# A change to a kernel

A Trainium2 kernel in Tile. Each change is traced through the code before it is run; then its result is given, and at the end why.

## The inputs

From the reference program:

~~~python
D_MODEL = 1024
BATCH = 1
SEQ = 512
DEPTH = 2
GRID_W = 64
NA_HEADS = 8
NA_HEAD_DIM = 64
NA_WIDTH = NA_HEADS * NA_HEAD_DIM
NA_ROWS = 8
NA_COLS = 16
Q_BLOCK_COLS = 16
KEY_BAND_COLS = Q_BLOCK_COLS + NA_COLS
N_COL_BLOCKS = GRID_W // Q_BLOCK_COLS
F_GROUPS = 4
F_GROUP_DIM = 128
F_WIDTH = F_GROUPS * F_GROUP_DIM
IN_COLS = 3 * NA_WIDTH + F_WIDTH + 2 * D_MODEL
D_FF = 2816
RMS_EPS = 1e-6
kernel_name = "hybrid_na_fnet_macaron_encoder"
_drawn_inputs = setup_inputs
def setup_inputs(seed: int = 0) -> dict:
    key = jax.random.key(seed)
    ks = jax.random.split(key, 20)
    L, D, F = DEPTH, D_MODEL, D_FF
    def w(k, shape, fan_in, mult=1.0):
        return jax.random.normal(k, shape, jnp.float32) * (mult * fan_in ** -0.5)
    def gain(k, shape):
        return 1.0 + 0.05 * jax.random.normal(k, shape, jnp.float32)
    return {
        "x": jax.random.normal(ks[0], (BATCH, SEQ, D), jnp.float32),
        "ffn1_norm": gain(ks[1], (L, D)),
        "ffn1_w_in": w(ks[2], (L, D, 2 * F), D),
        "ffn1_w_out": w(ks[3], (L, F, D), F),
        "mix_norm": gain(ks[4], (L, D)),
        "mix_w_in": w(ks[5], (L, D, IN_COLS), D),
        "mix_gate_bias": 0.1 * jax.random.normal(ks[6], (L, 2, D), jnp.float32),
        "na_rpb": 0.5 * jax.random.normal(ks[7], (L, NA_HEADS, 2 * NA_ROWS - 1, 2 * NA_COLS - 1), jnp.float32),
        "na_w_out": w(ks[8], (L, NA_WIDTH, D), NA_WIDTH),
        "f_w_out": w(ks[9], (L, F_WIDTH, D), F_WIDTH),
        "mix_w_o": w(ks[10], (L, D, D), D),
        "ffn2_norm": gain(ks[11], (L, D)),
        "ffn2_w_in": w(ks[12], (L, D, 2 * F), D),
        "ffn2_w_out": w(ks[13], (L, F, D), F),
        "final_norm": gain(ks[14], (D,)),
    }
def setup_inputs(seed=0):
    import zlib
    import numpy as np
    out = dict(_drawn_inputs(seed))
    spreads = {}
    factors = {'mix_gate_bias': 2.792}
    for name, (base, spread) in spreads.items():
        noise = np.random.default_rng([zlib.crc32(name.encode()), seed]).standard_normal(out[name].shape)
        drawn = base * np.exp(spread * noise) if base else spread * noise
        out[name] = __import__('jax').numpy.asarray(drawn.astype(out[name].dtype))
    for name, factor in factors.items():
        out[name] = (out[name] * factor).astype(out[name].dtype)
    return out
~~~

## The kernel

This version passes the check below. Parts that the changes do not touch are left out, as marked.

~~~python
from contextlib import ExitStack, nullcontext
import numpy as np
import concourse.bass as bass
import concourse.tile as tile
from concourse import mybir
from concourse._compat import with_exitstack
F32 = mybir.dt.float32
F32R = mybir.dt.float32r
BF16 = mybir.dt.bfloat16
I32 = mybir.dt.int32
AF = mybir.ActivationFunctionType
ALU = mybir.AluOpType
AX = mybir.AxisListType
P = 128
D = 1024
T = 512
# ... lines 17 to 22 left out
NH, DH = 8, 64
EPS = 1e-6
NEG = -1.0e30
WARM = 9
AHEAD = 2
# ... lines 28 to 77 left out
):
    nc = tc.nc
    V, S, G, PE = nc.vector, nc.scalar, nc.gpsimd, nc.tensor
    cp = ctx.enter_context(tc.tile_pool(name="cp", bufs=1))
    sp = ctx.enter_context(tc.tile_pool(name="sp", bufs=1))
    np_ = ctx.enter_context(tc.tile_pool(name="np", bufs=1))
    wp = ctx.enter_context(tc.tile_pool(name="wp", bufs=1))
# ... lines 85 to 88 left out
    def nm(s):
        uid[0] += 1
        return f"{s}_{uid[0]}"
    def slot(dt=F32, s="k", shape=(4, 256)):
        return kp.tile([P, *shape], dt, tag="k", name=nm(s), bufs=23)
    def hilo(s):
        t = slot(F32R, s, (2, T))
        return t[:, 0, :], t[:, 1, :]
    def bank(s="ps"):
        return pp.tile([P, T], F32, tag="ps", name=nm(s))
# ... lines 99 to 112 left out
    class Raw:
        def __init__(self, key, n=1024, plus=None):
            self.key, self.n, self.plus, self.t = key, n, plus, None
# ... lines 116 to 123 left out
    class Item:
        def __init__(self, raw, add=None, neg=False, stage=0, parts=1, pieces=1, then=None):
            self.raw, self.add, self.neg, self.stage, self.parts = raw, add, neg, stage, parts
            self.pieces, self.then = pieces, then
# ... lines 128 to 135 left out
        def prep(self, nxt):
            n = self.raw.n
            hi = wp.tile([P, 1024], F32R, tag="whi", name=nm("whi"), bufs=3)[:, 0:n]
            lo = wp.tile([P, 1024], F32R, tag="wlo", name=nm("wlo"), bufs=3)[:, 0:n]
            t = self.raw.t
            self.summed()
            if self.neg:
                S.activation(hi, t, AF.Copy, scale=-1.0)
                self.last = V.scalar_tensor_tensor(lo, t, -1.0, hi.bitcast(F32), ALU.mult, ALU.subtract)
            else:
                for c in range(0, n, n // self.parts):
                    cs = slice(c, c + n // self.parts)
                    S.activation(hi[:, cs], t[:, cs], AF.Copy)
                    if nxt:
                        nxt.summed()
                    self.last = V.tensor_tensor(lo[:, cs], t[:, cs], hi[:, cs].bitcast(F32), ALU.subtract)
            if self.then:
                G.dma_start(out=t, in_=wst[GRAN_AT[self.then]][:, 0:n], accum_op=ALU.add)
            self.out = (hi, lo)
# ... lines 155 to 216 left out
    class Stream:
        def __init__(self):
            self.items = stage_items()
            self.pos = self.loaded = self.prepped = 0
            self.stage = 0
            self.depth = FETCH
# ... lines 223 to 227 left out
        def prep(self, to):
            n = len(self.items)
            while self.prepped < min(to, n) and self.items[self.prepped].stage <= self.stage:
                self.fetch(self.prepped + self.depth)
                ahead = self.items[self.prepped + 1 : min(self.prepped + 2, self.loaded)]
                self.items[self.prepped].prep(ahead[0] if ahead else None)
                self.prepped += 1
# ... lines 235 to 239 left out
        def next(self, ahead=AHEAD):
            self.prep(self.pos + 1 + ahead)
            it = self.items[self.pos]
            self.pos += 1
            return it.out
    ws = Stream()
    raw_pool = [None]
    def mm3(ps, lh, ll, rh, rl, start, stop, again=False):
        PE.matmul(ps, lh, rh, start=start, stop=False, skip_group_check=again)
        PE.matmul(ps, lh, rl, start=False, stop=False, skip_group_check=again)
        PE.matmul(ps, ll, rh, start=False, stop=stop, skip_group_check=again)
    def split(hi, lo, src, scale=None):
        if scale is None:
            S.activation(hi, src, AF.Copy)
            V.tensor_tensor(lo, src, hi.bitcast(F32), ALU.subtract)
            return
        S.activation(hi, src, AF.Copy, scale=scale)
        V.scalar_tensor_tensor(lo, src, scale, hi.bitcast(F32), ALU.mult, ALU.subtract)
    def small(s, n=8):
        return sp.tile([P, 8], F32, tag=s, name=nm(s), bufs=2)[:, 0:n]
# ... lines 260 to 268 left out
    class Norm:
        def __init__(self, idx):
            self.idx = idx
            self.mix = idx % 3 == 1
            self.ssq = small("ssq")
            self.inv = {}
            self.raw = {}
            self.due = []
            self.h = [None, None]
            self.l = [None, None]
# ... lines 279 to 326 left out
        def inverse(self, tb, e, f):
            b = self.ssq[:, 4 + tb : 5 + tb]
            q, mh, r, t = small("sq", 1), small("mh", 1), small("inv", 1), small("rt", 1)
            self.inv[tb] = r
            S.activation(q, b, AF.Sqrt, scale=1.0 / D, bias=e)
            yield
            V.tensor_scalar(mh, b, -0.5 / D, f, ALU.mult, ALU.add)
            V.reciprocal(r, q)
            yield
            V.tensor_scalar(t, r, r, mh, ALU.mult, ALU.mult)
            V.tensor_scalar(r, t, 1.5, r, ALU.add, ALU.mult)
            yield
        def inverses(self, a):
            ms, q, r, t = small("ms", 2), small("sq", 2), small("r", 2), small("rt", 2)
            for b in range(2):
                self.inv[a + b] = r[:, b : b + 1]
            V.tensor_tensor(ms, self.ssq[:, a : a + 2], self.ssq[:, 4 + a : 6 + a], ALU.add)
            yield
            V.tensor_scalar(ms, ms, 1.0 / D, EPS, ALU.mult, ALU.add)
            S.activation(q, ms, AF.Sqrt)
            yield
            V.reciprocal(r, q)
            yield
            V.tensor_tensor(t, r, r, ALU.mult)
            yield
            V.scalar_tensor_tensor(t, t, -0.5, ms, ALU.mult, ALU.mult)
            yield
            V.scalar_tensor_tensor(r, t, 1.5, r, ALU.add, ALU.mult)
            yield
# ... lines 356 to 381 left out
        def spread(self, R):
# ... lines 383 to 385 left out
            src = bass.AP(tensor=row.tensor, offset=row.offset, ap=[[0, P], [1, T]])
            G.dma_start(out=R, in_=src)
    def late_low(parts, again=False):
        for ps, lh, ll, rh, _, start, _ in parts:
            PE.matmul(ps, lh, rh, start=start, stop=False, skip_group_check=again)
            PE.matmul(ps, ll, rh, start=False, stop=False, skip_group_check=again)
        for ps, lh, _, _, rl, _, stop in parts:
            PE.matmul(ps, lh, rl, start=False, stop=stop, skip_group_check=again)
    def product(ps, acts, kts, start, stop=True, again=False, hook=None, by_block=False, ahead=AHEAD):
        h, l, off = acts
        n = (len(kts) + 1) // 2
        def granule(i, w, b):
            res = []
# ... lines 399 to 420 left out
    def product_T(ps, acts, start):
        h, l, off = acts
        c = slice(off, off + 256)
        wh, wl = ws.next()
        for part in range(2):
            for m in range(2):
                to = ps[:, m * 256 : (m + 1) * 256]
                for k in range(4):
# ... lines 429 to 431 left out
                    else:
                        one = start and m == 0 and k == 0
                        PE.matmul(to, wh[:, z], h[:, k, c], start=one, stop=False, skip_group_check=True)
                        PE.matmul(to, wh[:, z], l[:, k, c], start=False, stop=False, skip_group_check=True)
# ... lines 436 to 438 left out
    def parts(src, s):
        h, l = slot(F32R, s + "h"), slot(F32R, s + "l")
        split(h, l, src)
        return h, l, 0
    K4 = list(range(4))
    def snap(ps):
        t = slot(F32, "sn", (2, T))
        for b in range(2):
            S.activation(t[:, b, :], ps[b], AF.Copy)
        return t
    def less(ps, t):
        for b in range(2):
            res = V.tensor_tensor(t[:, b, :], ps[b], t[:, b, :], ALU.subtract)
        return res
    def combos(norm, t4):
# ... lines 454 to 459 left out
        def combine(m):
            p, a, b, op = {
                5: ((0, 0), (0, 0), (0, 1), ALU.subtract),
                7: ((0, 1), (0, 1), (1, 1), ALU.subtract),
                6: ((0, 0), (1, 1), (0, 0), ALU.add),
                4: ((1, 0), (1, 0), (0, 0), ALU.subtract),
# ... lines 466 to 468 left out
            if m != 4 or not t4:
                acts[m] = (slot(F32R, f"t{m}h"), slot(F32R, f"t{m}l"), 0)
            h, l, _ = acts[m]
            S.activation(h, raw[p], AF.Copy)
            yield
            V.tensor_tensor(l, raw[p], h.bitcast(F32), ALU.subtract)
            yield
        return acts, combine
    def stage_ffn(norm, nxt, late):
        hx, lx = norm.h, norm.l
        at = {}
        def at_tile(h, j, c):
            if (h, j, c) not in at:
                at[h, j, c] = slot(F32, "at")
            return at[h, j, c]
        def to_at(a, j, f0, n):
            for q in range(0, n, 2):
                tr = bank("tr").rearrange("p (a b) -> p a b", a=2)
                for k in range(2):
                    for b in range(2):
                        PE.transpose(tr[:, k, b * P : (b + 1) * P], a[:, b, (q + k) * P : (q + k + 1) * P], ident)
                places = [PLACE[f0 + q + k] for k in range(2)]
                h, c, i = places[0]
                if places[1] == (h, c, i + 1):
                    S.activation(at_tile(h, j, c)[:, i : i + 2, :], tr, AF.Copy)
                else:
                    for k, (h, c, i) in enumerate(places):
                        S.activation(at_tile(h, j, c)[:, i, :], tr[:, k, :], AF.Copy)
# ... lines 497 to 500 left out
        def plain(kt, w, kk, js):
            wh, wl = w
            c = slice(kk * T, (kk + 1) * T)
            i, k = divmod(kt, 4)
            parts = []
            for j in js:
                for b in range(2):
                    t = slice((2 * j + b) * P, (2 * j + b + 1) * P)
                    parts.append((pcl[j][b], hx[i][:, k, t], lx[i][:, k, t], wh[:, c], wl[:, c], kt == 0, kt == DT - 1))
# ... lines 510 to 514 left out
        if first:
            for g in range(2):
                w = ws.next()
                for kk in range(2):
                    plain(2 * g + kk, w, kk, (0, 1))
            w2 = [ws.next(), ws.next()]
# ... lines 521 to 524 left out
            with tc.manual_schedule(engines={mybir.EngineType.DVE, mybir.EngineType.Activation}):
                b11, b12, b21, b22 = raw[0, 0], raw[0, 1], raw[1, 0], raw[1, 1]
                V.tensor_tensor(b11, b11, b12, ALU.subtract)
                V.tensor_tensor(b12, b12, b22, ALU.subtract)
# ... lines 529 to 533 left out
                V.tensor_tensor(b21, b21, b22, ALU.subtract)
                acts[6] = parts(b22, "t2")
                ws.prep(ws.pos + 3)
                norm.squares(0, 1)
                norm.squares(1, 1)
                split(*t4, b21)
        late_at = []
        def plain_out():
            for j in range(2):
                th = slot(F32, "th", (2, 256))
                for b in range(2):
                    c = 2 * j + b
                    S.activation(th[:, b, :], pcl[j][b][:, 0:256], AF.Tanh, scale=norm.rh[:, c : c + 1])
# ... lines 547 to 551 left out
                late_at.append((th, j, 0, 2))
        def settle_at():
            while late_at:
                to_at(*late_at.pop(0))
        def gate(g, j):
            th = slot(F32, "th", (2, T))
            for b in range(2):
                c = 2 * j + b
                S.activation(th[:, b, :], g[:, b, :], AF.Tanh, scale=norm.rh[:, c : c + 1])
# ... lines 561 to 568 left out
        def hl(src, c, s):
            n = len(CHUNK[0][c])
            h, l = slot(F32R, s + "h"), slot(F32R, s + "l")
            split(h[:, 0:n, :], l[:, 0:n, :], src)
# ... lines 573 to 576 left out
        def update(ps, i, j, sign, bs=(0, 1)):
# ... lines 578 to 581 left out
        for c in range(3):
            steps.append((1, c, lambda c=c: part(0, 0, c)))
        for c in range(3):
            steps.append((2, c, lambda c=c: part(1, 0, c)))
        for c in range(3):
            steps.append((5, c, lambda c=c: comb(part(0, 0, c), part(0, 0, c), part(0, 1, c), ALU.subtract)))
            steps.append((6, c, lambda c=c: comb(part(0, 0, c), part(0, 0, c), part(1, 1, c), ALU.add)))
            steps.append((7, c, lambda c=c: comb(part(0, 1, c), part(0, 1, c), part(1, 1, c), ALU.subtract)))
            steps.append((3, c, lambda c=c: part(1, 1, c)))
        for c in range(3):
            steps.append((4, c, lambda c=c: comb(part(1, 0, c), part(1, 0, c), part(0, 0, c), ALU.subtract)))
# ... lines 593 to 610 left out
        def half_gate(g, j):
            r = R[:, j * 256 : (j + 1) * 256].unsqueeze(1).to_broadcast([P, 2, 256])
            th = slot(F32, "th", (2, 256))
            V.tensor_tensor(g, g, r, ALU.mult)
            S.activation(th, g, AF.Tanh, scale=0.5)
# ... lines 616 to 620 left out
        def first_block():
            f0 = 2
            def snap_T(ps):
                t = slot(F32, "sn", (2, 256))
                S.activation(t, ps.rearrange("p (m t) -> p m t", m=2), AF.Copy)
                return t
            def less_T(ps, t):
                V.tensor_tensor(t, ps.rearrange("p (m t) -> p m t", m=2), t, ALU.subtract)
# ... lines 629 to 632 left out
            if len(norm.due) == 2:
                norm.quad(*norm.due.pop(0))
# ... lines 635 to 639 left out
            sb = snap(pb)
# ... lines 641 to 660 left out
            less(pa, sb)
# ... lines 662 to 666 left out
            times(z2, [sb[:, 0, :], sb[:, 1, :]], 1)
# ... lines 668 to 675 left out
            late_at.extend([(z2, 1, f0, 4), (z1, 0, f0, 4)])
        if not first:
            R = slot(F32, "R", (2, T))[:, 0, :]
            first_block()
        for jb in range(0 if first else 1, NB):
            f0 = 2 + 4 * jb
            if first and jb == 0:
                with tc.manual_schedule(engines={mybir.EngineType.DVE, mybir.EngineType.Activation}):
# ... lines 684 to 692 left out
                    sb = snap(pb)
                    norm.rstd()
            else:
                pa, pb, s1, sb = two(jb)
# ... lines 697 to 706 left out
            less(pa, sb)
# ... lines 708 to 710 left out
            times(z2, [sb[:, 0, :], sb[:, 1, :]], 1)
# ... lines 712 to 716 left out
            late_at += [(z2, 1, f0, 4), (z1, 0, f0, 4)]
        if late or nxt.mix:
            tc.keep_in_program_order(S.activation(small("sq", 1), ones, AF.Sqrt))
        ps = {}
        for i, (m, c, _) in enumerate(steps):
# ... lines 722 to 727 left out
            if m == 4 and c == 0 and nxt.mix:
                make(i + 2)
                ws.finish_stage()
                swap_pools(1)
            product(
                ps[key], made.pop(i), list(range(len(CHUNK[0][c]))), c == 0 and m in (1, 2, 3, 5, 7), c == 2,
# ... lines 734 to 737 left out
            if m == 4 and c == 0 and not late:
                with tc.manual_schedule(engines={mybir.EngineType.DVE, mybir.EngineType.Activation}):
# ... lines 740 to 750 left out
            if m == 4 and c == 0 and late:
                gf[0] = slot(F32, "gf", (D,))
# ... lines 753 to 774 left out
            elif late:
                with (
                    tc.issue_after(ws.items[-1].last.ins),
                    tc.manual_schedule(engines={mybir.EngineType.DVE, mybir.EngineType.Activation}),
                ):
                    ready = nxt.inverses(2)
                    next(ready)
                    gained(2, 0)
                    next(ready)
# ... lines 784 to 786 left out
                    scaled(nxt, 2)
                    update(ps[7], 1, 0, 1, (0,))
                    nxt.squares(1, 0, (0,))
                    root = [nxt.inverse(b, *nxt.terms(b)) for b in range(2)]
                    next(root[0])
                    gained(3, 0)
                    gained(3, 1)
                    scaled(nxt, 3)
                    update(ps[7], 1, 0, 1, (1,))
                    nxt.squares(1, 0, (1,))
                    next(root[1])
                    next(root[0])
                    gained(0, 0)
                    next(root[0])
                    gained(0, 1)
                    scaled(nxt, 0)
                    next(root[1])
                    next(root[1])
# ... lines 805 to 816 left out
    def gained(tb, i):
        if tb not in ob:
            ob[tb] = slot(F32, "o", (D,))
        o_, v, g, _ = half(tb, i)
        V.tensor_tensor(o_, v, g, ALU.mult)
    def scaled(norm, tb):
        o_, _, _, to = half(tb)
        S.activation(o_, o_, AF.Copy, scale=norm.inv[tb])
        nc.sync.dma_start(out=to, in_=o_)
    def whole(norm, tb, i):
        if tb not in ob:
            ob[tb] = slot(F32, "o", (D,))
        o_, v, g, to = half(tb, i)
        V.scalar_tensor_tensor(o_, v, norm.inv[tb], g, ALU.mult, ALU.mult)
        nc.sync.dma_start(out=to, in_=o_)
    def stage_mixer(l, norm, nxt):
# ... lines 833 to 839 stand in the diff
        xs = [(norm.h[i][:, k, :], norm.l[i][:, k, :]) for i in range(2) for k in range(4)]
        G.dma_start(out=ch, in_=chan)
        dfs, rots = [], []
        def constants():
            for _ in range(2):
                dfs.append(hilo("dft"))
            rt = slot(F32, "rot", (2, T))
            for hl in range(2):
                for c in range(2):
                    tc.keep_in_program_order(G.dma_start(out=dfs[c][hl], in_=dft[hl, c]))
# ... lines 850 to 858 stand in the diff
            def out():
                t = tmp(s="q")
                V.tensor_tensor(t, ps, R, ALU.mult)
                hi, lo = hilo("q")
                if scale is None:
                    S.activation(hi, t, AF.Copy)
                else:
                    S.activation(hi, t, AF.Copy, scale=scale)
                def rest():
                    if scale is None:
                        V.tensor_tensor(lo, t, hi.bitcast(F32), ALU.subtract)
                    else:
                        V.scalar_tensor_tensor(lo, t, scale, hi.bitcast(F32), ALU.mult, ALU.subtract)
                    return hi, lo
                return rest
            return out
# ... lines 875 to 881 stand in the diff
                        next(steps[m])
                step(5)
                def t1():
                    step(5, 2)
                    norm.squares(1, 0)
                pa = pair("A")
                product(pa, acts[1], K4, True, hook=t1)
                root = norm.rstd_steps()
                next(root)
                ws.items[ws.prepped + 1].summed()
                next(root)
                norm.spread(R)
                ws.prep(ws.pos + 3)
                low10 = norm.quad_high(*norm.due.pop(0))
                s1 = snap(pa)
                norm.low01()
                step(6, 2)
                pb = pair("B")
                product(pb, acts[5], K4, True, hook=low10)
                sb = snap(pb)
                S.activation(small("sq", 1), ones, AF.Exp)
                step(6)
                q0 = proj_T(DH**-0.5)
                step(7, 2)
                product(pa, acts[6], K4, False, again=True, hook=lambda: step(7))
                s2 = snap(pa)
                k0 = proj_T(None)
# ... lines 909 to 914 left out
                q1 = proj_T(DH**-0.5)
# ... lines 916 to 921 left out
                uh, ul = slot(F32R, "uh", (2, T)), slot(F32R, "ul", (2, T))
                S.activation(uh, s2, AF.Copy)
                q[1] = q1()
                norm.flip()
                product(pa, acts[7], K4, False, again=True, hook=lambda: V.tensor_tensor(ul, s2, uh.bitcast(F32), ALU.subtract))
                constants()
                S.activation(mir, mirror, AF.Copy)
                flipped = []
                for c in range(2):
                    pm = bank()
                    PE.matmul(pm, mir, uh[:, 1 - c, :], start=True, stop=False)
                    PE.matmul(pm, mir, ul[:, 1 - c, :], start=False, stop=True)
                    t = tmp(s="uf")
                    S.activation(t, pm, AF.Copy, scale=norm.rflip[:, c : c + 1])
                    flipped.append(t)
                less(pa, sb)
                k1 = proj_T(None)
                us, rest = [[], []], []
                for c in range(2):
                    for op in (ALU.add, ALU.subtract):
                        w = tmp(s="ue")
                        V.scalar_tensor_tensor(w, s1[:, c, :], norm.r[:, c : c + 1], flipped[c], ALU.mult, op)
                        hi, lo = hilo("u")
                        S.activation(hi, w, AF.Copy)
                        us[c].append((hi, lo))
                        rest.append((lo, w, hi))
# ... lines 948 to 969 stand in the diff
            for par in range(2):
                cs = slice(par * 256, (par + 1) * 256)
                for c in range(2):
# ... lines 973 to 1009 stand in the diff
                res = mp.tile([P, 3, 256], F32, tag="bm", name=nm("bm"), bufs=4)
                nc.sync.dma_start(out=res, in_=bias_in[(l * NH + 2 * hp + e)])
                bms[hp].append(res)
        def att_scores(i):
            hp, pr = divmod(i, 2)
            (qh, ql), (kh, kl) = q[hp], k[hp]
            ps = [bank(), bank()]
            for jj in range(2):
                j = 2 * pr + jj
                ks = slice(BAND[j] * 64, BAND[j] * 64 + 256)
                qs = slice(j * P, (j + 1) * P)
                for i, (a, b) in enumerate(((qh, kh), (qh, kl), (ql, kh))):
                    for e in range(2):
                        r = slice(64 * e, 64 * e + 64)
                        PE.matmul(
# ... lines 1025 to 1055 stand in the diff
                for e in range(2):
                    for c in range(2):
                        PE.transpose(
# ... lines 1059 to 1064 stand in the diff
                res.append((hi, lo))
            return res
        def att_out(i, p_):
            hp, pr = divmod(i, 2)
            po = bank()
            hs = slice(hp * P, (hp + 1) * P)
            for jj in range(2):
                ph, pl = p_[jj]
                for c in range(2):
                    vh, vl = vch[BAND[2 * pr + jj] + 2 * c]
                    cs = slice(c * 256, (c + 1) * 256)
                    mm3(po[:, jj * 256 : jj * 256 + 256], vh[:, hs], vl[:, hs], ph[:, cs], pl[:, cs], c == 0, c == 1)
            pv = po.rearrange("p (a e q) -> p a e q", a=2, e=2)
            oh, ol = [z[:, pr * 256 : pr * 256 + 256].rearrange("p (a q) -> p a q", a=2) for z in o[hp]]
# ... lines 1079 to 1085 stand in the diff
                att_out(i, pt_.pop(i))
        def att_next(hp):
            if hp:
                for i in (2 * hp - 2, 2 * hp - 1):
                    pt_[i] = att_trans(sc.pop(i))
            if hp < 4:
                ps = [att_scores(i) for i in (2 * hp, 2 * hp + 1)]
                for i, p in zip((2 * hp, 2 * hp + 1), ps):
                    sc[i] = att_probs(i, p)
        def rows_of(src, tb, w, kts=range(4), ps=None):
            ps = bank() if ps is None else ps
            t = slice(tb * P, (tb + 1) * P)
            for kt in kts:
                h_, l_ = src[kt]
                wh, wl = w[kt // 2]
                c = slice((kt % 2) * T, (kt % 2 + 1) * T)
                mm3(ps, h_[:, t], l_[:, t], wh[:, c], wl[:, c], kt == 0, kt == 3)
            return ps
        fs, ns = {}, {}
        def fill(src, to, i, w=None):
            ahead = w is not None
            w = w or [ws.next(), ws.next()]
            for tb in range(TB):
                if tb % 2 == 0:
                    to[i, tb // 2] = slot(F32, "fs", (2, T))
                    if ahead and tb == 0:
                        two = [rows_of(src, b, w, (0, 1, 2)) for b in range(2)]
                ps = rows_of(src, tb, w, (3,), two[tb]) if ahead and tb < 2 else rows_of(src, tb, w)
                S.activation(to[i, tb // 2][:, tb % 2, :], ps, AF.Copy)
                yield
        def gate_block(i, bias, acts, after):
            r = norm.r
            def arg(src, which, j):
                t = src if src is not None else slot(F32, "ga", (2, T))
                for b in range(2):
                    c = 2 * j + b
                    V.scalar_tensor_tensor(
                        t[:, b, :], pa[b] if src is None else t[:, b, :], r[:, c : c + 1],
                        bias[which][:, i * T : (i + 1) * T], ALU.mult, ALU.add,
                    )
                S.activation(t, t, AF.Tanh, scale=0.5)
# ... lines 1127 to 1130 left out
            def both(j):
                if j in done and (i, j) in ns:
                    V.tensor_tensor(fs[i, j], fs[i, j], ns[i, j], ALU.add)
                done.append(j)
# ... lines 1135 to 1144 left out
            for m in ORDER:
# ... lines 1146 to 1149 left out
                elif m == 5:
                    pb = pair("B")
                    product(pb, acts[5], K4, True)
                    sb = snap(pb)
                elif m == 6:
                    product(pa, acts[6], K4, False, again=True)
                    with tc.manual_schedule(engines={mybir.EngineType.Activation}):
# ... lines 1157 to 1162 left out
                elif m == 7:
                    product(pa, acts[7], K4, False, again=True)
                    less(pa, sb)
                    with_f(arg(sb, 1, 1), 1)
# ... lines 1167 to 1172 left out
                    with_f(arg(None, 1, 0), 0)
                if m in after:
                    after[m]()
            return ga if (i, 0) not in ns else [fs[i, 0], fs[i, 1]]
        def merge(i, ga, w, j):
            for b in range(2):
                ps = rows_of(o, 2 * j + b, w)
                g = ga[j][:, b, :]
                V.scalar_tensor_tensor(g, g, 1.0, ps, ALU.add, ALU.mult)
            V.tensor_tensor(ga[j], ga[j], fs[i, j], ALU.add)
        mq = {}
        def to_channels(i, ga, j):
            mq[i, j] = slot(F32, "mq")
            for q in range(2):
                tr = bank("tr").rearrange("p (a b) -> p a b", a=2)
                for k in range(2):
                    for b in range(2):
# ... lines 1190 to 1196 stand in the diff
        f_fill = f_rows()
# ... lines 1198 to 1226 stand in the diff
        bias_for(3)
        f_some(2)
        att_outs(1)
        f_some(1)
        B = {(i, j): [z[i].bitcast(F32)[:, :, j * 256 : (j + 1) * 256] for z in (hx, lx)] for i in range(2) for j in range(2)}
        def minus(p, q, s):
            t = [slot(F32, s), slot(F32, s)]
            for z in range(2):
                V.tensor_tensor(t[z], p[z], q[z], ALU.subtract)
                yield t
            V.tensor_tensor(t[0], t[0], t[1], ALU.add)
            yield t
        att_next(3)
        f_some(2)
        att_outs(2)
        f_some(1)
        first = minus(B[0, 0], B[0, 1], "t1")
        next(first)
        att_next(4)
        swap_pools(0)
        next(first)
        f_some(1)
        att_outs(3)
        t12, _ = next(first)
        ws.prep(ws.pos + 2)
        bias = []
        for which in range(2):
            b_ = slot(F32, "gb", (D,))
            src = bass.AP(tensor=gbias.tensor, offset=gbias.offset + (2 * l + which) * D, ap=[[0, P], [1, D]])
            nc.sync.dma_start(out=b_, in_=src)
            bias.append(b_)
        acts = {1: (hx[0], lx[0], 0), 2: (hx[1], lx[1], 0), 3: (hx[1], lx[1], 256), 4: (hx[0], lx[0], 256)}
        def high(src, s):
            h = slot(F32R, s + "h")
            S.activation(h, src, AF.Copy)
            return h
        def low(h, src, s):
            l_ = slot(F32R, s + "l")
            V.tensor_tensor(l_, src, h.bitcast(F32), ALU.subtract)
            return h, l_, 0
        with tc.manual_schedule(engines={mybir.EngineType.DVE, mybir.EngineType.Activation}):
            h1 = high(t12, "t1")
            ws.prep(ws.pos + 3)
            third = minus(B[0, 1], B[1, 1], "t3")
            next(third)
# ... lines 1272 to 1275 left out
            next(third)
            acts[6] = low(h2, t12, "t2")
            w = [ws.next(), ws.next()]
        for _ in fill(o, ns, 0, w):
            pass
        def behind_weights():
            return tc.issue_after(ws.items[ws.prepped - 1].last.ins)
        def third_parts():
            with behind_weights():
                t3, _ = next(third)
                h3 = high(t3, "t3")
                acts[7] = low(h3, t3, "t3")
        def fourth():
            with behind_weights():
                V.tensor_tensor(t12, B[1, 0][0], t12, ALU.subtract)
                V.tensor_tensor(t12, t12, B[1, 0][1], ALU.add)
                split(hx[0][:, :, 256:512], lx[0][:, :, 256:512], t12)
        ga0 = gate_block(0, bias, acts, {1: third_parts, 6: fourth})
        ga1 = gate_block(1, bias, acts, {5: lambda: to_channels(0, ga0, 1), 2: lambda: to_channels(0, ga0, 0)})
        m00, m01 = mq[0, 0], mq[0, 1]
        a1 = parts(m00, "m1")
        a5 = combo(m00, m00, m01, ALU.subtract, "m5")
        w = [ws.next(), ws.next()]
        merge(1, ga1, w, 1)
        merge(1, ga1, w, 0)
        pa = pair("wA")
        product(pa, a1, K4, True, hook=lambda: to_channels(1, ga1, 1))
# ... lines 1303 to 1311 left out
        V.tensor_tensor(m01, m01, m11, ALU.subtract)
# ... lines 1313 to 1316 left out
        with tc.manual_schedule(engines={mybir.EngineType.PE}):
            with tc.manual_schedule(engines={mybir.EngineType.DVE}):
                put(pc, 0, 0, 1, (0,))
                product(pa, a6, K4, False, again=True, ahead=1)
# ... lines 1321 to 1323 left out
                a4 = combo(m10, m10, m00, ALU.subtract, "m4")
# ... lines 1325 to 1331 left out
        product(pa, a4, K4, False, again=True, hook=lambda: nxt.quad(0, 1))
# ... lines 1333 to 1335 left out
    def put(ps, i, j, sign, bs=(0, 1)):
# ... lines 1337 to 1341 left out
    def ffn_raw(n):
        return scope_pool[0].tile([P, 1024], F32, tag="raw", name=nm("raw"), bufs=9)[:, 0:n]
    def mix_raw(n):
        return slot(F32, "raw", (1024,))
    scope_pool = [None]
    def swap_pools(kind, fetch=True):
# ... lines 1348 to 1350 left out
        name = nm("stage")
        scope_pool[0] = scope[0].enter_context(tc.tile_pool(name=name, bufs=1, reuse_waits="tile"))
# ... lines 1353 to 1357 left out
        if fetch:
            ws.enter(ws.stage + 1)
    S.dma_start(out=gn, in_=gains)
    swap_pools(0, False)
    norm = Norm(0)
    with tc.manual_schedule(engines={mybir.EngineType.SP}):
        for kts in ((0,), (1,), (2, 3), (4, 5), (6, 7)):
            src = slot(F32, "xt", (2, T))[:, 0 : len(kts), :]
            nc.sync.dma_start(out=src, in_=xtr[:, kts[0] : kts[-1] + 1, :])
            ws.fetch(kts[-1] // 2 + 1)
            for k, kt in enumerate(kts):
                norm.given(*divmod(kt, 4), src[:, k, :])
        ws.fetch(6)
# ... lines 1371 to 1373 left out
        ws.fetch(10)
# ... lines 1375 to 1377 left out
        norm, nxt = nxt, Norm(3 * l + 2)
        stage_mixer(l, norm, nxt)
        norm, nxt = nxt, Norm(3 * l + 3)
        stage_ffn(norm, nxt, l == L - 1)
        norm = nxt
# ... lines 1383 to 1391 left out
def _weights(g):
    wst = np.zeros((len(GRAN), P, 1024), np.float32)
    for l in range(L):
        for w in (1, 2):
# ... lines 1396 to 1406 left out
            for j in range(NB):
                c0 = 256 + T * j
                for i in range(2):
                    k1, k2 = (2 * i, 2 * i + 1), (4 + 2 * i, 5 + 2 * i)
                    for q, m, k in (("a", gate, k1), ("b", gate, k2), ("c", up, k1), ("d", up, k2)):
# ... lines 1412 to 1420 left out
        _, v, u, ga, gf = np.split(wi, [1024, 1536, 2048, 3072], axis=1)
        for i, z in enumerate(_qk_granules(wi)):
            wst[GRAN_AT[s, "qk", i]] = z
        def four(name, i, w1, c1, w2, c2):
            for z in range(2):
                k1, k2 = (2 * z, 2 * z + 1), (4 + 2 * z, 5 + 2 * z)
                for q, m, c, k in (("a", w1, c1, k1), ("b", w1, c1, k2), ("c", w2, c2, k1), ("d", w2, c2, k2)):
# ... lines 1428 to 1441 left out
def _bias(rpb):
    t = np.full((L * NH, P, 3, 256), NEG, np.float32)
# ... lines 1444 to 1446 left out
    for cls, j in ((0, 0), (1, 1), (2, 3)):
# ... lines 1448 to 1452 left out
        t[:, :, cls, :] = np.where(ok, tables[:, dr, dc], np.float32(NEG))
    return t
def _constants():
# ... lines 1456 to 1465 left out
    hi = _round12(full)
    dft = np.stack([hi, full - hi]).reshape(2, 2, P, T)
# ... lines 1468 to 1471 left out
    return dft, chan, np.eye(P, dtype=np.float32), rot
def kernel(**inputs):
# ... lines 1474 to 1486 left out
    bias = _bias(g["na_rpb"])
# ... lines 1488 to 1490 left out
    arrays = dict(xin=xin, xtr=xtr, wst=wst, gains=gains, gfin=gfin, gbias=gbias, bias=bias, dft=dft, chan=chan, ident=ident, rot=rot)
# ... lines 1492 to 1500 left out
~~~

## The check

Each version is built for the chip and then run in the instruction-level simulator with its race detector on. The run must end, and the outputs must be finite and agree with the reference within bounds. A version can fail by a data race, a semaphore race, a deadlock, NaN or inf, wrong values, a read of memory that it has not written, or a refusal by the build. The simulator fills memory that was never written with NaN and refuses most reads of bytes that still belong to an earlier tile. Tile gives a tile its slot at its first write; tiles of one tag take their slots in the order in which the code first writes them, while other ready work may be reordered; a deadlock over slots is found when the kernel is built.

## Change 1, to the kernel above

~~~diff
--- before.py
+++ after.py
@@ -833,7 +833,7 @@
         mp = mix_pool[0]
         mir = mp.tile([P, P], F32R, tag="mir", name=nm("mir"), bufs=1)
         def tmp(dt=F32, s="x"):
-            return mp.tile([P, T], dt, tag="tmp", name=nm(s), bufs=8)
+            return mp.tile([P, T], dt, tag="tmp", name=nm(s), bufs=11)
         ch = mp.tile([P, 2, 2, P], F32R, tag="ch", name=nm("ch"), bufs=1)
         R = mp.tile([P, T], F32, tag="R", name=nm("R"), bufs=1)
         hx, lx = norm.h, norm.l
@@ -850,9 +850,9 @@
                 src = bass.AP(tensor=rot.tensor, offset=rot.offset + hl * T, ap=[[0, P], [1, T]])
                 rots.append(rt[:, hl, :])
                 tc.keep_in_program_order(G.dma_start(out=rots[hl], in_=src))
-        def proj_T(scale):
+        def proj_T(scale, ahead=AHEAD):
             ps = bank()
-            wh, wl = ws.next()
+            wh, wl = ws.next(ahead)
             for kt in range(DT):
                 c = slice(kt * P, (kt + 1) * P)
                 mm3(ps, wh[:, c], wl[:, c], *xs[kt], kt == 0, kt == DT - 1)
@@ -875,7 +875,7 @@
         def proj_UV():
             acts, combine = combos(norm, None)
             ws.depth = 8
-            with tc.manual_schedule(engines={mybir.EngineType.DVE, mybir.EngineType.Activation}):
+            if True:
                 steps = {m: combine(m) for m in (5, 6, 7, 4)}
                 def step(m, n=1):
                     for _ in range(n):
@@ -948,22 +948,9 @@
                         if len(rest) > 1:
                             l_, w_, h_ = rest.pop(0)
                             V.tensor_tensor(l_, w_, h_.bitcast(F32), ALU.subtract)
-                vt = [None] * 4
-                def v_out(c, src):
-                    t = vt[c] = slot(F32R, "v", (2, T))
-                    split(t[:, 0, :], t[:, 1, :], src, norm.r[:, c : c + 1])
                 product(pa, acts[4], K4, False, again=True)
-                l_, w_, h_ = rest.pop(0)
-                V.tensor_tensor(l_, w_, h_.bitcast(F32), ALU.subtract)
-                k1 = k1()
-                v_out(2, sb[:, 0, :])
-                k[1] = k1()
-                v_out(3, sb[:, 1, :])
             ws.depth = FETCH
-            for b in range(2):
-                v_out(b, pa[b])
-            return us, vt
-        bt, yf = [], []
+            return us, rest[0], k1, [pa[0], pa[1], sb[:, 0, :], sb[:, 1, :]]
         def four_pos(g):
             ps = bank()
             gs = slice(g * P, (g + 1) * P)
@@ -973,37 +960,50 @@
                     uh, ul = u[c][par]
                     dh, dl = dfs[c]
                     mm3(ps[:, cs], uh[:, gs], ul[:, gs], dh[:, cs], dl[:, cs], c == 0, c == 1)
+            return ps
+        def rotated(ps, hook=None):
             m1, m2, b_ = tmp(s="m1"), tmp(s="m2"), tmp(s="bt")
             V.tensor_tensor(m1, ps, rots[0], ALU.mult)
             V.tensor_tensor(m2, ps, rots[1], ALU.mult)
+            if hook:
+                hook()
             V.tensor_tensor(b_[:, 0:256], m1[:, 0:256], m2[:, 256:512], ALU.add)
             V.tensor_tensor(b_[:, 256:512], m1[:, 256:512], m2[:, 0:256], ALU.subtract)
-            hi, lo = hilo("b")
-            split(hi, lo, b_)
-            bt.append((hi, lo))
-        def four_ch(g):
-            bh, bl = bt[g]
+            return b_
+        def high_of(t, s):
+            hi, lo = hilo(s)
+            S.activation(hi, t, AF.Copy)
+            def low_of():
+                V.tensor_tensor(lo, t, hi.bitcast(F32), ALU.subtract)
+                return hi, lo
+            return low_of
+        def four_ch(b):
+            bh, bl = b
             p1, p2 = bank(), bank()
             mm3(p1[:, 0:258], ch[:, 0, 0, :], ch[:, 0, 1, :], bh[:, 0:258], bl[:, 0:258], True, True)
             mm3(p2[:, 0:256], ch[:, 1, 0, :], ch[:, 1, 1, :], bh[:, 256:512], bl[:, 256:512], True, True)
+            return p1, p2
+        def four_q(p2):
             qs = tmp(s="fq")
             V.memset(qs[:, 0:1], 0.0)
             S.activation(qs[:, 1:256], p2[:, 1:256], AF.Copy)
+            return qs
+        def four_y(p1, qs):
             y = tmp(s="fy")
             V.tensor_tensor(y[:, 0:256], p1[:, 0:256], qs[:, 0:256], ALU.subtract)
             V.tensor_copy(y[:, 256:257], p1[:, 256:257])
             V.tensor_tensor(y[:, 511:256:-1], p1[:, 1:256], qs[:, 1:256], ALU.add)
+            return y
+        def four_high(y):
             hi, lo = hilo("y")
             yv = y.rearrange("p (r b c) -> p b r c", r=8, b=8)
             hv = hi.rearrange("p (b r c) -> p b r c", b=8, r=8)
             S.activation(hv, yv, AF.Copy)
-            V.tensor_tensor(lo.rearrange("p (b r c) -> p b r c", b=8, r=8), yv, hv.bitcast(F32), ALU.subtract)
-            yf.append((hi, lo))
+            def low_of():
+                V.tensor_tensor(lo.rearrange("p (b r c) -> p b r c", b=8, r=8), yv, hv.bitcast(F32), ALU.subtract)
+                return hi, lo
+            return low_of
         o, q, k, bms = [], {}, {}, {}
-        def proj_q(hp):
-            q[hp] = proj_T(DH**-0.5)()()
-        def proj_k(hp):
-            k[hp] = proj_T(None)()()
         def bias_for(hp):
             bms[hp] = []
             for e in range(2):
@@ -1025,31 +1025,42 @@
                             ps[e][:, jj * 256 : (jj + 1) * 256], a[r, qs], b[r, ks], start=i == 0, stop=i == 2
                         )
             return ps
-        def att_probs(i, ps):
-            hp, pr = divmod(i, 2)
-            s_ = [tmp(s="s"), tmp(s="s")]
-            nmx = sp.tile([P, 4], F32, tag="nmx", name=nm("nmx"), bufs=4)
-            sm = sp.tile([P, 4], F32, tag="sm", name=nm("sm"), bufs=4)
-            rs = sp.tile([P, 4], F32, tag="rs", name=nm("rs"), bufs=4)
-            for e in range(2):
+        class Probs:
+            def __init__(self, i, ps):
+                self.i, self.ps, self.s = i, ps, [tmp(s="s"), tmp(s="s")]
+                self.nmx, self.sm, self.rs = [
+                    sp.tile([P, 4], F32, tag=t, name=nm(t), bufs=4) for t in ("nmx", "sm", "rs")
+                ]
+            def maxes(self, e):
+                hp, pr = divmod(self.i, 2)
                 for jj in range(2):
                     c, z = slice(jj * 256, (jj + 1) * 256), 2 * e + jj
                     V.tensor_tensor_reduce(
-                        s_[e][:, c], ps[e][:, c], bms[hp][e][:, pr + jj, :], -1.0, -NEG, ALU.add, ALU.min, nmx[:, z : z + 1]
+                        self.s[e][:, c], self.ps[e][:, c], bms[hp][e][:, pr + jj, :], -1.0, -NEG, ALU.add, ALU.min,
+                        self.nmx[:, z : z + 1],
                     )
-            for e in range(2):
+            def exps(self, e):
                 for jj in range(2):
                     c, z = slice(jj * 256, (jj + 1) * 256), 2 * e + jj
-                    S.activation(
-                        s_[e][:, c], s_[e][:, c], AF.Exp, scale=-1.0, bias=nmx[:, z : z + 1], accum_out=sm[:, z : z + 1]
-                    )
-                V.reciprocal(rs[:, 2 * e : 2 * e + 2], sm[:, 2 * e : 2 * e + 2])
-            for e in range(2):
+                    t = self.s[e][:, c]
+                    S.activation(t, t, AF.Exp, scale=-1.0, bias=self.nmx[:, z : z + 1], accum_out=self.sm[:, z : z + 1])
+            def inverse(self, e):
+                V.reciprocal(self.rs[:, 2 * e : 2 * e + 2], self.sm[:, 2 * e : 2 * e + 2])
+            def scaled(self, e):
                 for jj in range(2):
                     c, z = slice(jj * 256, (jj + 1) * 256), 2 * e + jj
-                    S.activation(s_[e][:, c], s_[e][:, c], AF.Copy, scale=rs[:, z : z + 1])
-            return s_
-        def att_trans(s_):
+                    S.activation(self.s[e][:, c], self.s[e][:, c], AF.Copy, scale=self.rs[:, z : z + 1])
+        def att_probs(i, ps):
+            p_ = Probs(i, ps)
+            for e in range(2):
+                p_.maxes(e)
+            for e in range(2):
+                p_.exps(e)
+                p_.inverse(e)
+            for e in range(2):
+                p_.scaled(e)
+            return p_.s
+        def transposed(s_):
             res = []
             for jj in range(2):
                 pt = bank()
@@ -1059,6 +1070,11 @@
                             pt[:, (2 * c + e) * P : (2 * c + e + 1) * P],
                             s_[e][:, jj * 256 + c * P : jj * 256 + (c + 1) * P], ident,
                         )
+                res.append(pt)
+            return res
+        def att_trans(s_):
+            res = []
+            for pt in transposed(s_):
                 hi, lo = hilo("p")
                 with tc.high_priority():
                     split(hi, lo, pt)
@@ -1079,7 +1095,6 @@
             for e in range(2):
                 r = slice(64 * e, 64 * e + 64)
                 split(oh[r], ol[r], pv[r, :, e, :])
-        sc, pt_ = {}, {}
         def att_outs(hp):
             o.append(hilo("o"))
             for i in (2 * hp, 2 * hp + 1):
@@ -1190,7 +1205,7 @@
                         d = (2 * q + k) * P
                         PE.transpose(tr[:, k, b * P : (b + 1) * P], ga[j][:, b, d : d + P], ident)
                 S.activation(mq[i, j][:, 2 * q : 2 * q + 2, :], tr, AF.Copy)
-        u, vt = proj_UV()
+        yf = []
         def f_rows():
             for i in range(2):
                 yield from fill(yf, fs, i)
@@ -1198,29 +1213,119 @@
         def f_some(n):
             for _ in range(n):
                 next(f_fill)
-        for g in range(4):
-            four_pos(g)
-        proj_q(2)
-        bias_for(0)
-        vs = []
-        for s in range(3):
-            t = slot(F32R, "vs", (2, T))
-            nc.sync.dma_start(out=t[0:64].bitcast(F32), in_=vt[s][64:128].bitcast(F32))
-            nc.sync.dma_start(out=t[64:128].bitcast(F32), in_=vt[s + 1][0:64].bitcast(F32))
-            vs.append(t)
-        vch = {i: (t[:, 0, :], t[:, 1, :]) for i, t in ((0, vt[0]), (1, vs[0]), (2, vt[1]), (3, vs[1]), (4, vt[2]), (5, vs[2]), (6, vt[3]))}
-        att_next(0)
-        bias_for(1)
-        proj_k(2)
-        with tc.high_priority():
-            four_ch(0)
-            four_ch(1)
-        proj_q(3)
-        four_ch(2)
-        four_ch(3)
-        att_next(1)
+        vt = [None] * 4
+        with tc.manual_schedule(engines={mybir.EngineType.DVE, mybir.EngineType.Activation}):
+            u, (ul_, uw, uh_), k1, vsrc = proj_UV()
+            def v_high(b):
+                vt[b] = slot(F32R, "v", (2, T))
+                S.activation(vt[b][:, 0, :], vsrc[b], AF.Copy, scale=norm.r[:, b : b + 1])
+            def v_low(b):
+                V.scalar_tensor_tensor(
+                    vt[b][:, 1, :], vsrc[b], norm.r[:, b : b + 1], vt[b][:, 0, :].bitcast(F32), ALU.mult, ALU.subtract
+                )
+            with tc.manual_schedule(engines={mybir.EngineType.PE}):
+                V.tensor_tensor(ul_, uw, uh_.bitcast(F32), ALU.subtract)
+                fp = [four_pos(0), four_pos(1)]
+                bias_for(0)
+                v_high(0)
+                v_high(1)
+                k1 = k1()
+                bt = [rotated(fp[0])]
+                v_high(2)
+                v_high(3)
+                bh = [high_of(bt[0], "b")]
+                bt.append(rotated(fp[1]))
+                bh.append(high_of(bt[1], "b"))
+                k[1] = k1()
+                b_ = [bh[0](), bh[1]()]
+                q2 = proj_T(DH**-0.5)
+                v_low(0)
+                v_low(1)
+                p0, p1 = [Probs(i, att_scores(i)) for i in range(2)]
+                q2 = q2()
+                k2 = proj_T(None, 1)
+                p0.maxes(0)
+                p0.maxes(1)
+                p0.exps(0)
+                p1.maxes(0)
+                p0.inverse(0)
+                p0.exps(1)
+                p1.maxes(1)
+                p0.inverse(1)
+                p0.scaled(0)
+                p0.scaled(1)
+                q[2] = q2()
+                v_low(2)
+                v_low(3)
+                vs = []
+                for s in range(3):
+                    t = slot(F32R, "vs", (2, T))
+                    nc.sync.dma_start(out=t[0:64].bitcast(F32), in_=vt[s][64:128].bitcast(F32))
+                    nc.sync.dma_start(out=t[64:128].bitcast(F32), in_=vt[s + 1][0:64].bitcast(F32))
+                    vs.append(t)
+                bias_for(1)
+                f0, f1 = four_ch(b_[0]), four_ch(b_[1])
+                g0, g1 = four_q(f0[1]), four_q(f1[1])
+                k2 = k2()
+                y0 = four_y(f0[0], g0)
+                p1.exps(0)
+                p1.exps(1)
+                y1 = four_y(f1[0], g1)
+                y0 = four_high(y0)
+                y1 = four_high(y1)
+                fp = [four_pos(2), four_pos(3)]
+                def inverses():
+                    p1.inverse(0)
+                    p1.inverse(1)
+                bt = [rotated(fp[0], inverses)]
+                p1.scaled(0)
+                p1.scaled(1)
+                q3 = proj_T(DH**-0.5, 0)
+                bh = [high_of(bt[0], "b")]
+                bt.append(rotated(fp[1]))
+                ts = transposed(p0.s) + transposed(p1.s)
+                bh.append(high_of(bt[1], "b"))
+                q3 = q3()
+                ws.prep(ws.pos + 1)
+                ph = [high_of(t, "p") for t in ts]
+                ph = [h() for h in ph]
+                pt_ = {0: ph[0:2], 1: ph[2:4]}
+                p2, p3 = [Probs(i, att_scores(i)) for i in (2, 3)]
+                k3 = proj_T(None, 1)
+                p2.maxes(0)
+                p2.maxes(1)
+                p2.exps(0)
+                p2.exps(1)
+                b_ = [bh[0]()]
+                p3.maxes(0)
+                p2.inverse(0)
+                p2.inverse(1)
+                p3.maxes(1)
+                b_.append(bh[1]())
+                p2.scaled(0)
+                p2.scaled(1)
+                yf += [y0(), y1()]
+                f0, f1 = four_ch(b_[0]), four_ch(b_[1])
+                g0, g1 = four_q(f0[1]), four_q(f1[1])
+                k3 = k3()
+                y0 = four_y(f0[0], g0)
+                p3.exps(0)
+                y1 = four_y(f1[0], g1)
+                y0 = four_high(y0)
+                yf.append(y0())
+                y1 = four_high(y1)
+                p3.exps(1)
+                yf.append(y1())
+                k[2] = k2()
+                q[3] = q3()
+                p3.inverse(0)
+                p3.inverse(1)
+                p3.scaled(0)
+                p3.scaled(1)
+                k[3] = k3()
+                sc = {2: p2.s, 3: p3.s}
+                vch = {i: (t[:, 0, :], t[:, 1, :]) for i, t in ((0, vt[0]), (1, vs[0]), (2, vt[1]), (3, vs[1]), (4, vt[2]), (5, vs[2]), (6, vt[3]))}
         bias_for(2)
-        proj_k(3)
         att_outs(0)
         f_some(1)
         att_next(2)
~~~

### Trace

**Step 1. Hunks in order.**
- `tmp`: `bufs` goes from 8 to 11; each slot is 512 × 4 = 2048 B.
- `proj_T` gains `ahead`, passed to `ws.next`.
- `proj_UV`: its schedule wrapper becomes `if True:`. The V splits leave, and it returns `us, rest[0], k1, [pa[0], pa[1], sb[:,0,:], sb[:,1,:]]`.
- `four_pos` returns its bank. `rotated`, `high_of`, `four_q`, `four_y` and `four_high` hold the pieces of the old bodies.
- `att_probs` becomes class `Probs`, with `s` (tag tmp), `nmx`, `sm` and `rs`. `transposed` returns banks.
- The old driver is replaced by one hand order under manual DVE and Activation, mostly manual PE too. `sc`, `pt_` and `vch` are set there.

**Step 2. Names and closures.** `proj_UV` formerly ended with one `rest.pop(0)`; the earlier pops keep one by `if len(rest) > 1`, so `rest[0]` is that triple. The first new line, `V.tensor_tensor(ul_, uw, uh_.bitcast(F32), ...)`, writes its low part before `four_pos(0)` reads it. `k1 = k1()` runs `out`, and `k[1] = k1()` runs `rest`. The same two calls exist for q2, k2, q3 and k3. `inverses` reads `p1` from the mixer scope; does `four_ch` overwrite it? No, its `p1, p2 = bank(), bank()` is local to the function.

**Step 3. Weight order.** Old calls ran q2, k2, q3, k3. New ones do the same: `proj_T(DH**-0.5)`, `proj_T(None, 1)`, `proj_T(DH**-0.5, 0)`, `proj_T(None, 1)`. `whi` has 3 slots. The q2 call prepares up to q3, reusing the slot of the last U/V granule, whose matmuls are earlier on PE. `ws.prep(ws.pos + 1)` prepares k3 in q2's slot, and the last call prepares one more in k2's. Each slot comes from an earlier PE reader.

**Step 4. Values.** `exps` needs `nmx`: p0 and p1 have `maxes(e)` before `exps(e)`. The hook `inverses` follows `p1.exps(0)` and `p1.exps(1)`. `p1.scaled` follows the hook, and `transposed(p1.s)` comes later. p2 and p3 keep max, exp, inverse, scale. `ph[0:2]` and `ph[2:4]` map to `pt_[0]` and `pt_[1]`, both halves jj = 0, 1. `yf` receives g = 0, 1, then 2, 3, so `rows_of` finds its four `kt`. `sc = {2: p2.s, 3: p3.s}` is what `att_next(2)` pops. `vt` lows 0 to 3 are all written before the `vs` DMAs, and Tile supplies the cross-engine waits. Values agree with the old arithmetic.

**Step 5. Operands.** `V.scalar_tensor_tensor(vt[b][:,1,:], vsrc[b], norm.r..., vt[b][:,0,:]...)` has one PSUM tensor for b = 0, 1 and none for b = 2, 3. The Trainium skill's "PSUM — Partial Sum Buffer" allows VectorE one PSUM tensor input per instruction. `rotated` reads `ps` with SBUF `rots`, and `four_y` reads one PSUM operand with SBUF `qs`. GpSimd gets no PSUM operand.

**Step 6. PSUM banks, taking 8.** The pool's printed lines do not give `bufs`; the chip has 8.
- Entry: pa 2, k1 1, fp 2 = 5.
- After k1 and both `rotated` calls: pa 2, q2 1, scores 4, k2 1 = 8, each free without a later PE instruction.
- `four_ch` twice: 4 + k2 = 5, since all four `maxes` precede it on DVE. Then fp 2 makes 7 and q3 makes 8.
- Four transposes: both `four_y` calls precede, and with fp at most 2 and q3 that is 7.
- Scores 2 and 3: 4 + ts 4 = 8, after `q3()` has freed its bank. k3 waits for ts lows, earlier on DVE.
- Last `four_ch` pair: 4 + k3 = 5, after the p2 and p3 maxes.

No bank waits on an instruction behind its own waiter.

**Step 7. `tmp` slots.** Do 11 suffice under a fixed order? The middle is tightest. p0.s 2, p1.s 2, the k2 temporary 1, y0 and y1 2 (their lows come later), bt0 1 = 8. The second `rotated` adds m1, m2 and b_: 11 exactly. The transposes then free four. Later: k2, q3, y0, y1, b0, b1 = 6, p2.s makes 8, b0's low makes 7, p3.s makes 9. After b1, y0 and y1 lows: 6; then g0, g1, k3 and new y0 give 10; g0 goes before y1, 10 again. Eleven closes it.

**Step 8. `k` slots, 23.** Weight raws also take these. Holding at the `b` highs: dfs 2, rot 1, u 4, q0, k0, q1, k1 4, sb 1, vt 4 = 16. The raws ahead are plausibly q3, k3 and four f granules, 6, because the stage changes at `swap_pools(0)`; the fetch lines are left out. That gives 22, and two `b` pairs make 24. Is this a deadlock?

**Step 9. Correction to step 8.** PE has its own order. q2's matmuls and `att_scores(0)`, `att_scores(1)` wait on no `b` slot, and step 6 gives them banks. They release q0 and k0: 14 + 6 + 2 = 22. Then q3 is prepared (5 raws) and q2's pair arrives: 22. sb leaves: 21. The three `vs` would make 24, but `four_ch` needs only `b_`, and `four_pos(2)`, `four_pos(3)` need only u, dfs and banks. PE frees 2 + 6.

**Step 10. Later `k` points.** vt 4, vs 3, q1, k1, q2, k2, q3 5, y 2, b 2 = 16, raws 4, p 4 = 24. `att_scores(2)` and `att_scores(3)` depend on none of the p tiles and have four free banks, releasing q1 and k1: 22. At the end: vt 4, vs 3, y 4, q2, k2, q3, k3 4, p 4, o 1 = 20, plus f1 to f3 as raws = 23. It just fits. The raw count rests on unseen fetch lines.

**Step 11. Space and bias.** `tmp` grows by 3 × 2048 = 6144 B. The printed mixer pool is 22528 + 512 + 2048 + 2048 + 12288 = 39424 B, against the FFN scope's 9 × 4096 = 36864 B, so the peak grows by only 2560 B. The full total cannot be formed. `bm` has 4 slots: `bias_for(0)` and `bias_for(1)` fill them, and `bias_for(2)` comes after p0 to p3 have read them.

**Step 12. Weighing.** No wrong operand, missing writer or reversed dependency appears. The riskiest new demand is slots under the three-engine order: `tmp` at exactly 11 and `k` near 23. The first is closed by `bufs=11`; the second by `att_scores`, which PE reaches without waiting for the new `b` pairs, and by `four_ch` and `four_pos(2)`, which PE reaches without waiting for the `vs` tiles. The forecast is a pass; if it fails, deadlock over `k` slots is likeliest, then lack of space.

Verdict before the run: it passes the check (chance of passing: 77 in 100).

### Result

The version passed the check.

## Why change 1 passed

A near version read memory that it had not written, or went out of bounds:

~~~text
RuntimeError: Attempt to read data for sbuf tensor u_653_3387 (id: 571) accessed memory that's potentially conflicting with
  - raw_596_3115 (line 93, id: 521)
~~~

From that version to this one:

~~~diff
--- before.py
+++ after.py
@@ -1005,8 +1005,4 @@
             return low_of
         o, q, k, bms = [], {}, {}, {}
-        def proj_q(hp):
-            q[hp] = proj_T(DH**-0.5)()()
-        def proj_k(hp):
-            k[hp] = proj_T(None)()()
         def bias_for(hp):
             bms[hp] = []
@@ -1229,7 +1225,7 @@
                 )
             with tc.manual_schedule(engines={mybir.EngineType.PE}):
+                V.tensor_tensor(ul_, uw, uh_.bitcast(F32), ALU.subtract)
                 fp = [four_pos(0), four_pos(1)]
                 bias_for(0)
-                V.tensor_tensor(ul_, uw, uh_.bitcast(F32), ALU.subtract)
                 v_high(0)
                 v_high(1)
~~~

The place that could most easily have broken is the last low half of `u`. `proj_UV` leaves one triple, returned as `rest[0]`. `hilo("u")` is one tile with two halves: `S.activation(hi, w, AF.Copy)` fills the high half, and only `V.tensor_tensor(ul_, uw, uh_.bitcast(F32), ALU.subtract)` fills the low one. `four_pos(0)` and `four_pos(1)` read both through `mm3(ps[:, cs], uh[:, gs], ul[:, gs], ...)`.

The passing version writes that half before `fp = [four_pos(0), four_pos(1)]`, so Tile sees a read after a write and makes PE wait. The near version put the subtraction after those calls. The reads then had no earlier writer to wait for, and the tile, which got its slot at the high half's write, still held in its other half what a weight tile had left. The message says this: a read of `u_653_3387` met bytes of `raw_596_3115`, and `mix_raw` and `hilo` share tag `k`. That the half is `ul_` is likely; the message names the tile, not the half.

The deciding rule comes from the code and the check's statement: a read does not depend on a write traced after it, and most reads of another tile's remaining bytes are refused. The other hunk of the near diff has no part in it.

On a chip. No chip run of this version is shown, and a pass in the simulator leaves that open.

The trace in hindsight. Step 2 decided it: the new first line "writes its low part before `four_pos(0)` reads it", which is what the near version undid. Step 12 ranked slot counts as the riskiest demand and did not repeat this order. Recounted: 11 `tmp` slots at the second `rotated`, 24 reduced to 22 and finally 23 `k` slots, and 39424 B against 36864 B all hold. Steps 6, 8, 9, 10 and 11 rest on left-out lines: the PSUM pool's `bufs`, the fetch depth and raw count, and how `mix_pool` is scoped. The pass settles that the build found no deadlock over slots and no lack of space; the exact raw count stays unconfirmed.

To carry over. When a split's deferred low half is carried out of a helper and hand-placed under a manual schedule, check that its write stands in the code before the first matmul that reads that half; the high half's write already gives the tile its slot.
